# A change to a kernel

A Trainium2 kernel in raw Bass. Each change is traced through the code before it is run; then its result is given, and at the end why.

## The inputs

From the reference program:

~~~python
D_MODEL = 1024
BATCH = 1
SEQ = 128
DEPTH = 2
DEC_BATCH = 1
DEC_SEQ = 256
PAST_LEN = 128
GRID_W = 64
Q_BLOCK = 128
ROPE_THETA = 10000.0
RMS_EPS = 1e-6
LN_EPS = 1e-5
CONV_CH = D_MODEL // 2
CONV_WIDTH = 31
CONV_PAD = CONV_WIDTH // 2
HEAD_DIM = 64
GQA_HEADS = (D_MODEL // 2) // HEAD_DIM
GQA_KV_HEADS = 2
GQA_GROUP = GQA_HEADS // GQA_KV_HEADS
EVEN_SPLITS = [2 * CONV_CH, 2 * CONV_CH + GQA_HEADS * HEAD_DIM, 2 * CONV_CH + (GQA_HEADS + GQA_KV_HEADS) * HEAD_DIM]
EVEN_IN = 2 * CONV_CH + (GQA_HEADS + 2 * GQA_KV_HEADS) * HEAD_DIM
EVEN_OUT = CONV_CH + GQA_HEADS * HEAD_DIM
DIFF_HD = 64
DIFF_HEADS = (D_MODEL // 2) // (2 * DIFF_HD)
DIFF_W = DIFF_HEADS * 2 * DIFF_HD
LAMBDA_INIT = 0.8 - 0.6 * math.exp(-0.3 * 1)
MLA_HEADS = 8
MLA_NOPE = 64
MLA_ROPE = 32
MLA_QK = MLA_NOPE + MLA_ROPE
MLA_V = 64
MLA_Q_RANK = 256
MLA_KV_RANK = 128
ODD_SPLITS = [DIFF_W, 2 * DIFF_W, 3 * DIFF_W, 3 * DIFF_W + MLA_Q_RANK, 3 * DIFF_W + MLA_Q_RANK + MLA_KV_RANK]
~~~

The reference program's inputs, by name, type and shape:

~~~text
x_prompt: float32 [1, 128, 1024]
x_sample: float32 [1, 256, 1024]
cache_l0_gqa_k: float32 [1, 128, 2, 64]
cache_l0_gqa_v: float32 [1, 128, 2, 64]
cache_l1_diff_k: float32 [1, 128, 4, 2, 64]
cache_l1_diff_v: float32 [1, 128, 4, 128]
cache_l1_mla_ckv: float32 [1, 128, 128]
cache_l1_mla_krope: float32 [1, 128, 32]
c: float32 [1, 1024]
c_ctx: float32 [1024]
l0_ada_w: float32 [1024, 6144]
l0_ada_b: float32 [6144]
l0_norm1_g: float32 [1024]
l0_norm2_g: float32 [1024]
l0_w_in: float32 [1024, 1792]
l0_conv_dw_w: float32 [31, 512]
l0_conv_dw_b: float32 [512]
l0_conv_ln_g: float32 [512]
l0_conv_ln_b: float32 [512]
l0_q_norm_g: float32 [64]
l0_k_norm_g: float32 [64]
l0_w_out: float32 [1024, 1024]
l0_ffn_w1: float32 [1024, 2816]
l0_ffn_w3: float32 [1024, 2816]
l0_ffn_w2: float32 [2816, 1024]
l1_ada_w: float32 [1024, 6144]
l1_ada_b: float32 [6144]
l1_norm1_g: float32 [1024]
l1_norm2_g: float32 [1024]
l1_w_in: float32 [1024, 1952]
l1_diff_q_norm_g: float32 [64]
l1_diff_k_norm_g: float32 [64]
l1_lambda_q1: float32 [64]
l1_lambda_k1: float32 [64]
l1_lambda_q2: float32 [64]
l1_lambda_k2: float32 [64]
l1_diff_subln_g: float32 [128]
l1_mla_q_a_norm_g: float32 [256]
l1_mla_w_qb: float32 [256, 768]
l1_mla_kv_a_norm_g: float32 [128]
l1_mla_w_kvb: float32 [128, 1024]
l1_mla_q_norm_g: float32 [96]
l1_mla_k_norm_g: float32 [96]
l1_w_out: float32 [1024, 1024]
l1_router_w: float32 [1024, 8]
l1_moe_w1: float32 [8, 1024, 1408]
l1_moe_w3: float32 [8, 1024, 1408]
l1_moe_w2: float32 [8, 1408, 1024]
~~~

## The kernel

This version passes the check below. Parts that the changes do not touch are left out, as marked.

~~~python
import math
from contextlib import ExitStack
import numpy as np
import concourse.bass as bass
from concourse import mybir
F32 = mybir.dt.float32
F32R = mybir.dt.float32r
U32 = mybir.dt.uint32
I32 = mybir.dt.int32
ACT = mybir.ActivationFunctionType
ALU = mybir.AluOpType
AX = mybir.AxisListType
P = 128
D = 1024
KD = D // P
NT = 3
TOK = NT * P
NC = 512
CT = NC // P
# ... lines 20 to 23 left out
COUT = CLEN - 2 * PAD
CONV = [2, 3, 1, 0]
AHEAD_CONV = 2
HD = 64
DIFF_W = 512
MLA_H, NOPE, ROPE, VD, QR, KVR = 8, 64, 32, 64, 256, 128
QK = NOPE + ROPE
LAMBDA_INIT = 0.8 - 0.6 * math.exp(-0.3 * 1)
NE = 8
FE = 1408
# ... lines 34 to 45 left out
CG = 32
NCG = P // CG
FRONT, EARLY, LATE = ADA // 3, ADA, 2 * ADA // 3
PREP_ASIDES = 2
# ... lines 50 to 55 stand in the diff
DOWN_ROWS = [(0, 4), (4, 8), (8, FT)]
UPS = 2 * len(UP_COLS)
HALF_UNITS = UPS + 2 * len(DOWN_ROWS)
GS = 4
# ... lines 60 to 69 left out
JOB_A, JOB_B, JOB_T = 4, 12, 5
JOB_GROUPS = [("u", 0), ("u", 1), ("u", 2), ("u", 3), ("d", 0), ("b", 0), ("b", 1), ("b", 2), ("d", 1),
              ("b", 3), ("b", 4), ("b", 5)]
JOB_BANK = [0, 1, 2, 3, 0, 2, 3, 0, 1, 2, 3, 1]
# ... lines 74 to 84 left out
C_IOTA, C_EPS = 898, 906
# ... lines 86 to 112 left out
def trunk_step(nc, A, out):
    ctx = ExitStack()
    with ctx:
        def sb(name, shape, dt=F32):
            return ctx.enter_context(nc.sbuf_tensor(name, shape, dt))
        def sem(name):
            return ctx.enter_context(nc.semaphore(name))
# ... lines 120 to 122 left out
        work = sb("work", [P, NT * FE])
# ... lines 124 to 134 left out
        stats = sb("stats", [P, 160])
# ... lines 136 to 149 left out
        def phase(*specs):
            with ExitStack() as own:
                return [own.enter_context(nc.sbuf_tensor(n, s, d)) for n, s, d in specs]
        cpad32, gains = phase(("cpad32", [P, KD, CG], F32), ("gains", [P, 1216], F32))
        raw_tail = sb("raw_tail", [P, 2048])
# ... lines 155 to 161 left out
        zd, qT1, kT1, PT1, cdk, cdv = phase(
            ("zd", [P, NT, 3 * DIFF_W], F32), ("qT1", [P, 4, TOK], F32), ("kT1", [P, 4, 4 * P], F32),
            ("PT1", [P, 2, TOK], F32), ("cdk", [P, DIFF_W], F32), ("cdv", [P, DIFF_W], F32))
# ... lines 165 to 171 left out
        jcst = hf[:, 0, 0:3 * P]
        xn = work[:, 0:NT * D].rearrange("p (t n) -> p t n", t=NT)
        gs = work[:, 0:GS * TOK].rearrange("p (b n) -> p b n", b=GS)
# ... lines 175 to 183 stand in the diff
        avg = cst[:, C_LN:C_LN + P]
        eps_rms = cst[:, C_EPS:C_EPS + 1]
        eps_ln = cst[:, C_EPS + 1:C_EPS + 2]
        G = {}
        at = 0
        for name, n in (("l0_q_norm_g", HD), ("l0_k_norm_g", HD), ("l1_diff_q_norm_g", HD),
                        ("l1_diff_k_norm_g", HD), ("l1_lambda_q1", HD), ("l1_lambda_k1", HD),
                        ("l1_lambda_q2", HD), ("l1_lambda_k2", HD), ("l1_diff_subln_g", P),
                        ("l1_mla_q_a_norm_g", QR), ("l1_mla_kv_a_norm_g", KVR),
                        ("l1_mla_q_norm_g", QK), ("l1_mla_k_norm_g", QK)):
            G[name] = gains[:, at:at + n]
            at += n
        V_N = {(0, 0): 0, (0, 1): 8, (1, 0): 16, (1, 1): 24}
        V_DWB, V_LNG, V_LNB = 32, 36, 40
        V_ADA = 44
        psA = [ctx.enter_context(nc.psum_tensor(f"psA{i}", [P, 512], F32)) for i in range(3)]
        psB = [ctx.enter_context(nc.psum_tensor(f"psB{i}", [P, 512], F32)) for i in range(3)]
        psT = [ctx.enter_context(nc.psum_tensor(f"psT{i}", [P, 512], F32)) for i in range(2)]
# ... lines 202 to 275 left out
        first = {}
        groups = {"A": 0, "B": 0, "T": 0}
        def takes(name, a=0, b=0, t=0):
            first[name] = dict(groups)
            groups["A"] += a
            groups["B"] += b
            groups["T"] += t
        takes("setup", t=2)
        for l in range(2):
            takes(("norm", l, 0), t=KD)
            if l == 0:
                takes("in0", a=CT, b=NT * QKV0 + CT)
                takes("prep0", t=4)
                takes("attend0", a=24, b=3, t=24 + NT)
                takes("lnorm", t=2)
            else:
# ... lines 292 to 301 stand in the diff
                takes("router", b=NT)
            if l == 0:
                takes(("ffn", l), a=FT * 2, b=(FT + 2 * NT) * 2)
            else:
                takes("tables", b=1)
                takes("tokens", a=2 * NT, b=2 * NT)
                takes("jobs")
# ... lines 309 to 322 left out
        psT_full, psT_free = sem("psT_full"), sem("psT_free")
# ... lines 324 to 328 left out
        state_out = sem("state_out")
# ... lines 330 to 334 left out
        root = sem("root")
        ms_ready = sem("ms_ready")
        xn_ready = sem("xn_ready")
        hT_hi = sem("hT_hi")
        hT_lo = sem("hT_lo")
        mod_part = sem("mod_part")
        z_ready = sem("z_ready")
# ... lines 342 to 347 stand in the diff
        comb_ready = sem("comb_ready")
        back_free = sem("back_free")
        gather_full = sem("gather_full")
# ... lines 351 to 381 left out
        H, at = {}, 0
# ... lines 383 to 429 left out
            if u < base["lat", 1]:
                return base["lat", 1] - 1
            return base["out", 1] - 1 if u < base["out", 1] else n_units - 1
# ... lines 433 to 441 stand in the diff
        def yv(c):
            return cpad[:, c, 0:TOK]
        def load_shape(h):
# ... lines 445 to 448 left out
        def raw_half(h):
            _, k0, k1, _, n = load_shape(h)
            i = h % RAW_SLOTS
            t = (raw[:, i * HSLOT:(i + 1) * HSLOT] if i < 4 else
                 gate_b[:, 0, :, :].rearrange("p c n -> p (c n)") if i == 4 else raw_tail)
# ... lines 454 to 548 left out
        def heads_of(prep, m):
            if prep == 0:
                z, heads, hd, sq = zq[:, m, 0:640], 10, HD, work[:, (1242, 2528)[m % 2]:(1242, 2528)[m % 2] + 640]
            elif prep == 1:
                z, heads, hd = zd[:, m % NT, m // NT * DIFF_W:(m // NT + 1) * DIFF_W], 8, HD
                sq = work[:, 1248 + m % 2 * DIFF_W:1248 + (m % 2 + 1) * DIFF_W]
            else:
                z, heads, hd = latent_tile(m), MLA_H, QK
                sq = scr[:, 256:1024] if ITEMS2.index(m) % 2 == 0 else hf[:, :, :].rearrange("p a b -> p (a b)")
            z, sq = (v.rearrange("p (h d) -> p h d", h=heads) for v in (z, sq))
# ... lines 559 to 618 left out
        def _(sp):
# ... lines 620 to 627 left out
            def load_in_order(a, b):
                for n in range(a, b):
# ... lines 630 to 633 left out
                    if order[n] == ("unit", base["out", 1] + 1):
                        sp.wait_ge(psT_free, first["attend2"]["T"])
# ... lines 636 to 696 left out
            sp.wait_ge(state_out, 16 * 6)
        @block.gpsimd
        def _(pool):
# ... lines 700 to 704 left out
            def gate_bias(l):
                for gate in range(2):
                    for c in range(2):
                        src = A[f"l{l}_ada_b"][(3 * gate + 2) * D:(3 * gate + 3) * D]
                        pool.dma_start(gate_b[:, gate, c, :], src.partition_broadcast(P)).then_inc(gate_bias_in, 16)
            def add(b):
                for j in range(YC):
                    for t in range(NT):
                        pool.wait_ge(psB_free, b + j * NT + t + 1)
                        dst = x[:, t, j * YN:(j + 1) * YN]
                        pool.tensor_tensor(dst, dst, ytmp[:, t, :], ALU.add).then_inc(x_added, 1)
            gate_bias(0)
            pool.wait_ge(psT_full, 2)
# ... lines 718 to 721 left out
            for n, (w, c) in enumerate(p_taps):
                if n == AHEAD_CONV * CW:
                    pool.wait_ge(z_ready, 1)
                    pool.dma_start(out[2].rearrange("b s h d -> (b s) (h d)"), zq[:, 0, 512:640]).then_inc(state_out, 16)
                    pool.dma_start(out[3].rearrange("b s h d -> (b s) (h d)"), zq[:, 0, 640:768]).then_inc(state_out, 16)
# ... lines 727 to 729 left out
                if w > 1:
                    pool.wait_ge(conv_chain_p, adds_before(p_taps.index((w - 1, c)) + 1))
                pool.tensor_tensor(yc[:, c, :], yc[:, c, :], tap_product(n), ALU.add).then_inc(conv_chain_p, 1)
# ... lines 733 to 736 left out
            for n in range(2):
                for t, dst in add_half(n):
                    pool.wait_ge(*((psA_free, oa + t + 1) if n == 0 else (psB_free, ob + t + 1)))
                    pool.tensor_tensor(dst, dst, yff[:, t, :], ALU.add).then_inc(x_added, 1)
            for e in range(2):
                for n in range(2):
                    for t, dst in add_half(n):
                        pool.wait_ge(psB_free, down_group(e, n, t) + 1)
                        pool.tensor_tensor(dst, dst, yff[:, t, :], ALU.add).then_inc(x_added, 1)
# ... lines 746 to 750 left out
            pool.wait_ge(state_out, 32)
            pool.wait_ge(z_ready, Z1 + NT + 1)
            pool.wait_ge(psB_free, first["in1"]["B"] + 24)
            pool.dma_start(out[4].rearrange("b s h j d -> (b s) (h j d)"), zd[:, 0, 512:1024]).then_inc(state_out, 16)
            pool.dma_start(out[5].rearrange("b s h d -> (b s) (h d)"), zd[:, 0, 1024:1536]).then_inc(state_out, 16)
            pool.wait_ge(state_out, 64)
            pool.wait_ge(z_ready, Z_LAT)
            pool.dma_start(out[6][0], zm[:, 0, QR:QR + KVR]).then_inc(state_out, 16)
            pool.dma_start(out[7][0], zm[:, 0, QR + KVR:416]).then_inc(state_out, 16)
            scaling = [0]
            def scale_link(ins):
                scaling[0] += 1
                ins.then_inc(pool_chain, 1)
                pool.wait_ge(pool_chain, 1 + scaling[0])
            for n, m in enumerate(ROTATED):
# ... lines 766 to 768 left out
                cos, sin = (cst[:, at + (t - 1) * ROPE:at + t * ROPE].unsqueeze(1).to_broadcast([P, MLA_H, ROPE])
# ... lines 770 to 772 left out
                if m >= NT:
                    gain = G["l1_mla_k_norm_g"][:, NOPE:QK].unsqueeze(1).to_broadcast([P, MLA_H, ROPE])
                    scale_link(pool.tensor_tensor(z, z, gain, ALU.mult))
                scale_link(pool.tensor_tensor(rot[:, :, 0:h], z[:, :, h:ROPE], sin[:, :, 0:h], ALU.mult))
                scale_link(pool.tensor_tensor(rot[:, :, h:ROPE], z[:, :, 0:h], sin[:, :, h:ROPE], ALU.mult))
# ... lines 778 to 783 stand in the diff
            def job(i, p):
                n = job_number(i, p)
                for c in range(2):
                    for t in range(NT):
                        pool.wait_ge(back_free, BACKS * n + BACKS + NT * c + t + 1)
                        pool.tensor_tensor(y_rows(t, c), y_rows(t, c), ytj[(NT * c + t) % 2],
                                           ALU.add).then_inc(y_added, 1)
# ... lines 791 to 797 left out
            pool.tensor_tensor(x[:, 0, DN:D], x[:, 0, DN:D], y_rows(0, 1), ALU.add).then_inc(x_done_p, 1)
        @block.scalar
        def _(act):
            chain = [0]
            def link(ins):
                chain[0] += 1
                ins.then_inc(act_chain, 1)
                act.wait_ge(act_chain, chain[0])
# ... lines 806 to 817 left out
            def table_of(function):
                tables[0] += 1
                act.activation(marks[0:1, tables[0]:tables[0] + 1], cst[0:1, 0:1], function)
            roots = [0]
            def square_root(o, i, scale, eps):
                roots[0] += 1
                act.wait_ge(ms_ready, roots[0])
                act.activation(o, i, ACT.Sqrt, scale=scale, bias=eps).then_inc(root, 1)
            norms = [0]
            def norm_sums():
# ... lines 828 to 837 left out
                for t in range(NT):
# ... lines 839 to 841 left out
                    act.activation(stats[:, 4 + t:5 + t], stats[:, 56 + t:57 + t], ACT.Sqrt, scale=1.0 / D,
                                   bias=stats[:, 60 + t:61 + t]).then_inc(sumsq, 1)
# ... lines 844 to 850 left out
            def feature(f):
# ... lines 852 to 854 left out
                act.wait_ge(psT_full, g + 1)
# ... lines 856 to 870 left out
            def o_split(a, t):
                k = otgroup(a, t)
                act.wait_ge(psT_full, k + 1)
                act.copy(hTh[:, ATT[a]["ft"]:ATT[a]["ft"] + 4, t * P:(t + 1) * P],
                         psT[k % 2][:, :].rearrange("p (f n) -> p f n", f=4)).then_inc(hT_hi, 1)
            taps = [0]
            def tap():
# ... lines 878 to 882 left out
                src, k = cpad[:, c, w:w + COUT], dww[:, w * CT + c:w * CT + c + 1]
                if w == 0:
                    act.wait_ge(psB_free, conv_group(CONV.index(c)) + 1)
# ... lines 886 to 889 left out
                act.mul(tap_product(n), src, k).then_inc(tap_made, 1)
# ... lines 891 to 895 left out
            def spread_out(d):
# ... lines 897 to 899 left out
                dst, src = spread_view(d)
                act.copy(dst, src).then_inc(spread_free, 1)
# ... lines 902 to 909 left out
            def attend(a):
                f = first[f"attend{a}"]
                table_of(ACT.Exp)
                for s in range(NS):
# ... lines 914 to 916 left out
                    if s >= 2:
                        act.wait_ge(psT_full, tgroup(a, s - 2) + 1)
                    act.activation(Pb[:, s % 2, 0:n], score_bank(s)[:, 0:n], ACT.Exp, scale=-1.0,
                                   bias=stats[:, 32 + s:33 + s],
                                   accum_out=stats[:, 64 + column(a, s):65 + column(a, s)]).then_inc(psA_free, 1)
# ... lines 922 to 926 left out
                    if a == 0 and s == OUT_SPLIT:
                        split_to(ou)
                    if a == 1 and s == LAT_SPLIT:
# ... lines 930 to 945 stand in the diff
                for e in range(2):
                    for j in range(HALF_UNITS):
                        step(fu + HALF_UNITS * e + j)
# ... lines 949 to 959 left out
            def qk_root(hd, heads, at=0):
                square_root(stats[:, RT + at:RT + at + heads], stats[:, SS + at:SS + at + heads], 1.0 / hd, eps_rms)
            act.wait_ge(c_in, 16 * 3)
            table_of(ACT.Silu)
# ... lines 964 to 987 left out
            def squares(prep, m):
                z, _, _, sq = heads_of(prep, m)
                if prep == 2 and m >= NT:
# ... lines 991 to 994 left out
                    act.copy(z[:, :, NOPE:QK], kr.unsqueeze(1).to_broadcast([P, MLA_H, ROPE])).then_inc(keys_part, 1)
                    key_copies[0] += 2
                    act.wait_ge(keys_part, key_copies[0])
                act.activation(sq, z, ACT.Square).then_inc(squares_made, 1)
            def transposed_in(g, dst):
                act.wait_ge(psT_full, g + 1)
                act.copy(dst, psT[g % 2][0:dst.shape[0], :].rearrange("p (f n) -> p f n", f=4)).then_inc(psT_free, 1)
# ... lines 1002 to 1054 left out
            act.activation(stats[:, 90:92], stats[:, 88:90], ACT.Exp).then_inc(lam_e, 1)
# ... lines 1056 to 1064 left out
            g0 = first["prep1"]["T"]
            act.wait_ge(psB_free, first["in1"]["B"] + 24)
            squares(1, 4)
            for q in range(3):
                k = first["latT"]["T"] + q
                act.wait_ge(psT_full, k + 1)
                dst = hTh[:, 4 + q, :] if q < 2 else ckvT(hTh)
                act.copy(dst, psT[k % 2][:, 0:TOK if q < 2 else 4 * P]).then_inc(hT_hi, 1)
            squares(1, 5)
            for n, (k, t) in enumerate(TURNS1):
                transposed_in(g0 + n, (qT1, kT1)[k][:, :, t * P:(t + 1) * P])
                if n in (0, 4):
                    qk_root(HD, 8)
            attend(1)
            for g in range(14):
                j = g // NT if g < 2 * NT else 2 + (g - 2 * NT) // 4
                step(base["lat", 1] + j)
                if g % 2:
                    b = first["lat"]["B"] + g
# ... lines 1084 to 1089 stand in the diff
                if g in (9, 11):
                    qk_root(QK, MLA_H, MLA_H * (g // 11))
            g0 = first["prep2"]["T"]
            act.wait_ge(psB_free, first["lat"]["B"] + 14)
            def turned_heads(p):
                m = TURNS2[p]
                t = m if m < NT else m - NT
                for half in range(2):
                    transposed_in(g0 + 2 * p + half,
                                  (qT2 if m < NT else kT2)[0:QK, 4 * half:4 * half + 4, t * P:(t + 1) * P])
# ... lines 1100 to 1115 left out
            act.activation(rt[:, 4:7], rt[:, 0:3], ACT.Exp).then_inc(logit_e, 1)
# ... lines 1117 to 1176 left out
            def transposed(half, n):
                for g in (2 * half, 2 * half + 1):
                    tiles = TURNS[g]
                    act.wait_ge(psT_full, first["jobs"]["T"] + g + 2 + JOB_T * n)
# ... lines 1181 to 1190 left out
        def _(pe):
# ... lines 1192 to 1220 left out
            def turn(l, w, f):
# ... lines 1222 to 1227 left out
                last.then_inc(psT_full, 1)
# ... lines 1229 to 1297 left out
            def attend(a):
                cfg, f = ATT[a], first[f"attend{a}"]
                for i in range(NS + 2):
# ... lines 1301 to 1306 left out
                    if 1 <= i <= NS:
# ... lines 1308 to 1311 left out
                        for k in range(len(keys_of(s // 8))):
                            last = pe.transpose(psT[g % 2][:, k * P:(k + 1) * P],
                                                Pb[:, s % 2, k * P:(k + 1) * P], ident)
                        last.then_inc(psT_full, 1)
                    if i >= 2:
# ... lines 1317 to 1322 left out
                        vs = cfg["head"](s)[2]
                        for k, v in enumerate(vs):
                            last = pe.matmul(pv_bank(m)[:, c:c + cfg["n"]], cfg["PT"][:, s % 2, k * P:(k + 1) * P],
# ... lines 1326 to 1340 stand in the diff
                wh, wl = by_k(hi_of(u), u), by_k(lo_of(u), u)
                pe.wait_ge(lo_ready, u + 1)
                for t in tiles:
# ... lines 1344 to 1363 left out
            def average(n):
# ... lines 1365 to 1367 left out
                src = yc if n == 0 else cpad
# ... lines 1369 to 1371 left out
                last.then_inc(psT_full, 1)
# ... lines 1373 to 1416 left out
            pe.transpose(psB[0][:, 0:2 * KD], stage_c[:, :], ident[0:2 * KD, 0:2 * KD]).then_inc(c_turned, 1)
# ... lines 1418 to 1442 left out
            for d in range(FRONT):
# ... lines 1444 to 1448 left out
                if d == 1:
                    pe.wait_ge(const_in, 16 * 12)
                    pe.transpose(psT[0][:, 0:108], stage[0:108, :], ident[0:108, 0:108]).then_inc(psT_full, 1)
                    pe.transpose(psT[1][:, 0:CW * CT], stage_w[0:CW * CT, :],
                                 ident[0:CW * CT, 0:CW * CT]).then_inc(psT_full, 1)
# ... lines 1454 to 1481 left out
            for t in range(NT):
# ... lines 1483 to 1486 left out
                last.then_inc(psT_full, 1)
# ... lines 1488 to 1496 left out
            for t in range(4):
                src = zq[:, t, 512:640] if t < 3 else ck0[:, :]
# ... lines 1499 to 1520 left out
            for q in range(3):
                free_t(g0 + q)
                for t in range(3 if q < 2 else 4):
                    src = cckv[:, :] if t == 3 else zm[:, t, q * P:(q + 1) * P]
# ... lines 1525 to 1528 left out
            for n, (k, t) in enumerate(TURNS1):
# ... lines 1530 to 1532 left out
                for j in range(4):
                    if t == NT:
                        src = cdk[:, j * P:(j + 1) * P]
                    else:
                        src = zd[:, t, k * DIFF_W + j * P:k * DIFF_W + (j + 1) * P]
# ... lines 1538 to 1549 left out
            for n in range(14):
                pe.wait_ge(*item_ready(TURNS2[n // 2]))
                free_t(g0 + n)
                for j in range(4):
                    h = n % 2 * 4 + j
                    src = latent_tile(TURNS2[n // 2])[:, h * QK:(h + 1) * QK]
# ... lines 1556 to 1587 left out
            def gather(m, n, pieces=range(4)):
# ... lines 1589 to 1591 left out
                for q in of_pieces(pieces):
                    if q >= 2:
                        pe.wait_ge(gather_free, q - 1 + KD * m)
                    src = (toks_h, toks_l)[q // 4]
# ... lines 1596 to 1608 left out
            def bank_free(b, n):
                before = next(g % JOB_B for g in range(b - 1 + JOB_B, b - 1, -1) if JOB_BANK[g % JOB_B] == JOB_BANK[b])
# ... lines 1611 to 1615 left out
            def products(h, n, stat):
                m, k0, k1, c0, cols = load_shape(h)
                wh, wl = (half_of(w, h).rearrange("p (k n) -> p k n", k=k1 - k0) for w in (Wh, Wl))
                q, half = h % 4, h // 8
# ... lines 1620 to 1683 left out
        def _(dve):
            chain = [0]
            def link(ins):
                chain[0] += 1
                ins.then_inc(dve_chain, 1)
                dve.wait_ge(dve_chain, chain[0])
# ... lines 1690 to 1697 left out
            asked, lows = [0], [0]
            def ask_root(ins):
                ins.then_inc(ms_ready, 1)
                asked[0] += 1
                dve.wait_ge(root, asked[0])
            def low(dst, src, hi):
                lows[0] += 1
                dve.wait_ge(hT_hi, lows[0])
                dve.tensor_tensor(dst, src, hi.bitcast(F32), ALU.subtract).then_inc(hT_lo, 1)
            def mods(l, w):
# ... lines 1708 to 1712 left out
                gain = vecs[:, V_N[l, w]:V_N[l, w] + KD].unsqueeze(2).to_broadcast([P, KD, 2])
                dve.scalar_tensor_tensor(out=scale[:, :, :], in0=mod[:, 2 * w + 1, :, :], scalar=1.0, in1=gain,
                                         op0=ALU.add, op1=ALU.mult).then_inc(mods_ready, 1)
            def front_mods(p):
                dve.wait_ge(spread_free, 2 * p + 2)
                f = slice(2 * p, 2 * p + 2)
                for k in range(2):
                    at = V_ADA + k * KD + 2 * p
                    part = mod[:, k, f, :]
                    ins = dve.tensor_tensor(part, part, vecs[:, at:at + 2].unsqueeze(2).to_broadcast([P, 2, 2]), ALU.add)
                    link(ins)
                at = V_N[0, 0] + 2 * p
                dve.scalar_tensor_tensor(out=scale[:, f, :], in0=mod[:, 1, f, :], scalar=1.0,
                                         in1=vecs[:, at:at + 2].unsqueeze(2).to_broadcast([P, 2, 2]),
                                         op0=ALU.add, op1=ALU.mult).then_inc(mods_ready, 1)
            norms = [0]
            def norm(l, w):
                n, g0 = norms[0], first["norm", l, w]["T"]
                norms[0] += 1
                if n == 3:
                    dve.wait_ge(state_out, 96)
                for t in range(NT):
                    dve.wait_ge(sumsq, NT * n + t + 1)
                    link(dve.reciprocal(stats[:, 28 + t:29 + t], stats[:, 4 + t:5 + t]))
                    ins = dve.tensor_scalar(xn[:, t, :], x[:, t, :], stats[:, 28 + t:29 + t], None, ALU.mult)
                    if t < NT - 1:
                        link(ins)
                ins.then_inc(xn_ready, 1)
# ... lines 1741 to 1750 left out
            def sums_item(prep, m, at=0):
                _, heads, _, sq = heads_of(prep, m)
                dve.wait_ge(squares_made, PREP_AT[prep] + (ITEMS2.index(m) if prep == 2 else m) + 1)
                dve.tensor_reduce(stats[:, SS + at:SS + at + heads], sq, AX.X, ALU.add).then_inc(ms_ready, 1)
                asked[0] += 1
                return asked[0]
            def rms_item(prep, m):
                dve.wait_ge(root, sums_item(prep, m))
# ... lines 1759 to 1761 left out
            def rms_heads(z, heads, hd):
                sq = scr[:, 0:heads * hd].rearrange("p (h d) -> p h d", h=heads)
# ... lines 1764 to 1791 left out
            def tap():
                if taps[0] < CW:
                    w, c = taps[0], CONV[3]
                    src, k = cpad[:, c, w:w + COUT], dww[:, w * CT + c:w * CT + c + 1]
                    if w == 0:
                        ins = dve.tensor_scalar(yc[:, c, :], src, k, vecs[:, V_DWB + c:V_DWB + c + 1],
                                                ALU.mult, ALU.add)
                    else:
                        dve.wait_ge(conv_chain, taps[0])
                        ins = dve.scalar_tensor_tensor(out=yc[:, c, :], in0=src, scalar=k, in1=yc[:, c, :],
                                                       op0=ALU.mult, op1=ALU.add)
                    ins.then_inc(conv_chain, 1)
                    taps[0] += 1
            def gate_out(d):
# ... lines 1806 to 1809 left out
                dst, src = spread_view(d)
                dve.tensor_tensor(dst, src, dst, ALU.add).then_inc(spread_free, 1)
# ... lines 1812 to 1818 left out
            def attend(a):
                cfg, f = ATT[a], first[f"attend{a}"]
                per = cfg["per"]
                for i in range(NS + 2):
# ... lines 1823 to 1830 left out
                    if 1 <= i <= NS:
# ... lines 1832 to 1834 left out
                        dve.wait_ge(psT_full, g + 1)
                        if s >= 2:
                            dve.wait_ge(*pv_signal(a, s - 2))
                        dve.tensor_copy(cfg["PT"][:, s % 2, 0:n], psT[g % 2][:, 0:n]).then_inc(psT_free, 1)
# ... lines 1839 to 1842 left out
                    if a == 2 and i - 1 in LAST_SPLITS:
                        split_to(base["out", 1] + LAST_SPLITS[i - 1])
                    if i >= 2:
# ... lines 1846 to 1854 stand in the diff
                lows[0] += 1
                dve.wait_ge(hT_hi, lows[0])
                link(dve.tensor_tensor(hTl[:, c, t * P:(t + 1) * P],
                                       psT[k % 2][:, :].rearrange("p (f n) -> p f n", f=4),
                                       hTh[:, c, t * P:(t + 1) * P].bitcast(F32), ALU.subtract))
                nothing().then_inc(psT_free, 1)
                nothing().then_inc(hT_lo, 1)
            def cfg_ft(a):
                return ATT[a]["ft"]
            def rows_ready(a, m):
                cfg, f = ATT[a], first[f"attend{a}"]
                per, n = cfg["per"], cfg["n"]
                t = m * per // 8
                g = f["B"] + m
                dve.wait_ge(psB_full, g + 1)
                dve.wait_ge(psA_free, f["A"] + (m + 1) * per)
# ... lines 1871 to 1878 stand in the diff
                    dve.wait_ge(psB_free, g + 1)
                    nothing().then_inc(o_ready, 1)
                    return
# ... lines 1882 to 1904 stand in the diff
                    dve.wait_ge(x_added, n - 2)
                dve.wait_ge(psB_full, g + 1)
                gb = gate_b[:, 0, 0 if t == 0 else 1, j * YN:(j + 1) * YN]
# ... lines 1908 to 1947 left out
            dve.wait_ge(psT_full, 2)
            dve.tensor_copy(vecs[:, :], psT[0][:, 0:108]).then_inc(psT_free, 1)
# ... lines 1950 to 1952 left out
            def gated_value(n):
# ... lines 1954 to 1956 left out
                for at, tok, w in CSEG:
                    ins = dve.tensor_tensor(cpad[:, CONV[n], at:at + w], psB[g % 3][:, tok:tok + w],
# ... lines 1959 to 1961 left out
                ins.then_inc(psB_free, 1)
# ... lines 1963 to 1977 left out
            dve.wait_ge(gains_in, 16 * len(G))
# ... lines 1979 to 1998 left out
            dve.wait_ge(psT_full, g + 1)
            for c in range(CT):
                ins = dve.tensor_tensor(yc[:, c, :], yc[:, c, :], psT[g % 2][:, 0:COUT], ALU.subtract)
                if c < CT - 1:
                    link(ins)
            ins.then_inc(psT_free, 1)
            dve.wait_ge(psT_free, g + 1)
            for c in range(CT):
                ins = dve.tensor_tensor(cpad[:, c, 0:COUT], yc[:, c, :], yc[:, c, :], ALU.mult)
                if c < CT - 1:
                    link(ins)
            ins.then_inc(ln_in, 1)
            g += 1
            dve.wait_ge(psT_full, g + 1)
            link(dve.tensor_copy(hf[:, 0, 0:P], psT[g % 2][:, 0:P]))
            dve.tensor_copy(hf[:, 0, P:TOK], psT[g % 2][:, 2 * PAD + P:COUT]).then_inc(psT_free, 1)
# ... lines 2015 to 2026 left out
            dve.wait_ge(state_out, 32)
            ffn()
            for n, (q, k) in enumerate((("l1_lambda_q1", "l1_lambda_k1"), ("l1_lambda_q2", "l1_lambda_k2"))):
                link(dve.tensor_tensor(scr[:, 0:HD], G[q], G[k], ALU.mult))
                ins = dve.tensor_reduce(stats[:, 88 + n:89 + n], scr[:, 0:HD], AX.X, ALU.add)
                if n == 0:
                    link(ins)
            ins.then_inc(lam_in, 1)
            dve.wait_ge(x_added, 18)
            norm(1, 0)
            def item1(m):
                t = m % NT
                z = rms_item(1, m)
                if m < NT:
                    scaled(z, 8, HD, 0, G["l1_diff_q_norm_g"], -(HD ** -0.5))
                else:
                    scaled(z, 8, HD, 0, G["l1_diff_k_norm_g"])
                (rope(z, 8, HD, t, C_COS, C_SIN) if t else nothing()).then_inc(z_ready, 1)
                dve.wait_ge(z_ready, Z1 + m + 1)
            for j in range(8):
# ... lines 2047 to 2050 left out
                if j in (1, 2):
                    at, n, name = ((0, QR, "l1_mla_q_a_norm_g"), (QR, KVR, "l1_mla_kv_a_norm_g"))[j - 1]
                    z = zm[:, :, at:at + n]
                    rms_heads(z, NT, n)
                    scaled(z, NT, n, 0, G[name])
                    if j == 2:
                        nothing().then_inc(z_ready, 1)
                if j == 3:
# ... lines 2059 to 2064 stand in the diff
                    dst = zd[:, t, (j - 2) * 256:(j - 1) * 256] if j >= 2 else (
                        zm[:, t, 0:256] if j == 0 else zm[:, t, 256:416])
                    columns_out(u, first["in1"]["B"] + NT * j + t, dst)
                if j == 0:
                    step(u)
            dve.wait_ge(psB_free, first["in1"]["B"] + 24)
            g0 = first["latT"]["T"]
            for q in range(3):
# ... lines 2073 to 2076 left out
                dve.wait_ge(hT_hi, lows[0])
                link(dve.tensor_tensor(dst, psT[g % 2][:, 0:n], hi.bitcast(F32), ALU.subtract))
                nothing().then_inc(psT_free, 1)
                nothing().then_inc(hT_lo, 1)
# ... lines 2081 to 2086 stand in the diff
            link(dve.tensor_tensor(gq[:, 0:NOPE], gq[:, 0:NOPE], gk[:, 0:NOPE], ALU.mult))
            def latent_item(p):
                m, at, more = ITEMS2[p], MLA_H * (p % 2), None
                z = heads_of(2, m)[0]
                link(dve.reciprocal(stats[:, RC + at:RC + at + MLA_H], stats[:, RT + at:RT + at + MLA_H]))
# ... lines 2092 to 2094 left out
                if m < NT:
                    link(dve.tensor_tensor(z, z, gq.unsqueeze(1).to_broadcast([P, MLA_H, QK]), ALU.mult))
                elif m not in ROTATED:
                    zr = z[:, :, NOPE:QK]
                    link(dve.tensor_tensor(zr, zr, gk[:, NOPE:QK].unsqueeze(1).to_broadcast([P, MLA_H, ROPE]),
# ... lines 2100 to 2102 left out
            for g in range(14):
                j = g // NT if g < 2 * NT else 2 + (g - 2 * NT) // 4
                step(base["lat", 1] + j)
                if g % 2:
                    dve.wait_ge(lat_out, g // 2 + 1)
# ... lines 2108 to 2113 stand in the diff
                    dve.wait_ge(root, request)
                    request = latent_item(0)
            dve.wait_ge(psB_free, b0 + 14)
            for p in range(1, 7):
                dve.wait_ge(root, request)
                request = latent_item(p)
            attend(2)
# ... lines 2121 to 2156 left out
            def choose(e, n, start, p):
                if isinstance(e, int):
                    src = slot[:, :, e]
                else:
                    src = slot[:, :, bass.ds(e, 1)].rearrange("p t e -> p (t e)")
                dve.tensor_scalar(slot_e[:, p or 0, :], src, start, None, ALU.subtract).then_inc(place_ready, 1)
                dve.wait_ge(place_ready, n + 1)
                for t in range(NT):
                    ins = dve.tensor_scalar(pick[:, t, chosen(p)], jcst[:, 2 * P:3 * P], slot_e[:, p or 0, t:t + 1],
                                            None, ALU.is_equal)
                    ins.then_inc(pick_ready if t == NT - 1 and p != 0 else pick_part, 1)
# ... lines 2168 to 2178 left out
            def turned(half, n):
# ... lines 2180 to 2196 left out
            def job(i, p):
# ... lines 2198 to 2208 left out
                for h in range(LOADS):
# ... lines 2210 to 2212 left out
                    if h == 2:
                        dve.wait_ge(psT_full, f["T"] + 1 + JOB_T * n)
                        dve.tensor_copy(pickT[:, :], psT[0][:, 0:TOK]).then_inc(psT_free, 1)
                    if h == 4:
                        dve.wait_ge(back_free, BACKS * n + BACKS)
                        src = comb[:, :, e] if p is not None else comb[:, :, bass.ds(e, 1)].rearrange("p t e -> p (t e)")
                        dve.tensor_copy(comb_e[:, :], src).then_inc(comb_ready, 1)
# ... lines 2220 to 2258 left out
            for c in range(2):
# ... lines 2260 to 2263 left out
                dve.tensor_tensor(x[:, 1:NT, cols], x[:, 1:NT, cols], yq[:, :, cols], ALU.add).then_inc(x_done_q, 1)
                if c == 0:
                    link(dve.tensor_tensor(y_rows(0, 0), y_rows(0, 0), gate_b[:, 1, 0, cols], ALU.mult))
                    dve.tensor_tensor(x[:, 0, cols], x[:, 0, cols], y_rows(0, 0), ALU.add).then_inc(x_done_q, 1)
_OUTS = [(1, P, D), (1, 2 * P, D), (1, P, 2, HD), (1, P, 2, HD), (1, P, 4, 2, HD), (1, P, 4, 2 * HD),
         (1, P, KVR), (1, P, ROPE)]
def kernel(**inputs):
# ... lines 2271 to 2276 left out
    A = {n[3:]: nc.dram_tensor(n, a.shape, mybir.dt.from_np(a.dtype), kind="ExternalInput").ap()
# ... lines 2278 to 2282 left out
~~~

## The check

Each version is built for the chip and then run in the instruction-level simulator with its race detector on. The run must end, and the outputs must be finite and agree with the reference within bounds. A version can fail by a data race, a semaphore race, a deadlock, NaN or inf, wrong values, a read of memory that it has not written, or a refusal by the build. The simulator fills memory that was never written with NaN and refuses most reads of bytes that still belong to an earlier tile.

## Change 1, to the kernel above

~~~diff
--- before.py
+++ after.py
@@ -50,6 +50,7 @@
 LATE_FROM = 6
 LAT_SPLIT = 23
 LAST_SPLITS = {12: 0, 18: 1}
+DIFF_AT = (4, 7, 10)
 OUT_SPLIT = 23
 AHEAD = S - 1
 UP_COLS = [(c, min(c + 2 * P, FE)) for c in range(0, FE, 2 * P)]
@@ -175,9 +176,9 @@
         yff = work[:, GS * TOK:GS * TOK + NT * DN].rearrange("p (b n) -> p b n", b=NT)
         zm = work[:, 0:NT * 416].rearrange("p (t n) -> p t n", t=NT)
         osb = work[:, 1248:1760]
-        od = work[:, 1760:2016]
         Pb = work[:, 2784:3552].rearrange("p (b n) -> p b n", b=2)
         otok = work[:, 3552:4064]
+        odiff = raw_tail[:, 0:NT * DIFF_W].rearrange("p (t n) -> p t n", t=NT)
         ysil = work[:, 0:CT * TOK].rearrange("p (c n) -> p c n", c=CT)
         ytmp = scr[:, 0:3 * YN].rearrange("p (b n) -> p b n", b=3)
         ident = cst[:, C_ID:C_ID + P]
@@ -292,10 +293,10 @@
                 takes("in1", b=24)
                 takes("latT", t=3)
                 takes("prep1", t=7)
-                takes("attend1", a=24, b=6, t=24 + NT)
+                takes("attend1", a=24, b=6, t=24)
                 takes("lat", b=14)
                 takes("prep2", t=14)
-                takes("attend2", a=24, b=3, t=24 + NT)
+                takes("attend2", a=24, b=3, t=24 + 2 * NT)
             takes(("out", l), **(dict(b=NT * YC) if l else dict(a=NT, b=NT)))
             takes(("norm", l, 1), t=KD)
             if l == 1:
@@ -342,6 +343,8 @@
         bias_ready = sem("bias_ready")
         pv_done = sem("pv_done")
         o_ready = sem("o_ready")
+        diff_scaled = sem("diff_scaled")
+        diff_ready = sem("diff_ready")
         x_added = sem("x_added")
         ln_in = sem("ln_in")
         ln_out = sem("ln_out")
@@ -433,9 +436,14 @@
         def otile_at(t):
             return 8 * t + 12
         def tgroup(a, s):
-            return first[f"attend{a}"]["T"] + s + sum(otile_at(t) <= s for t in range(NT - 1))
+            turned = sum(otile_at(t) <= s for t in range(NT - 1)) if a != 1 else 0
+            if a == 2:
+                turned += sum(at <= s for at in DIFF_AT)
+            return first[f"attend{a}"]["T"] + s + turned
         def otgroup(a, t):
-            f = first[f"attend{a}"]["T"]
+            if a == 1:
+                return first["attend2"]["T"] + DIFF_AT[t] + t
+            f = first[f"attend{a}"]["T"] + (NT if a == 2 else 0)
             return f + otile_at(t) + t if t < NT - 1 else f + 8 * NT + NT - 1
         def ckvT(h):
             return h[:, 6:8, :].rearrange("p a b -> p (a b)")[:, 0:4 * P]
@@ -778,6 +786,13 @@
                 scale_link(pool.tensor_tensor(z, z, cos, ALU.mult))
                 pool.tensor_tensor(z, z, rot, ALU.add).then_inc(turned_in, 1)
                 pool.wait_ge(turned_in, n + 1)
+            pool.wait_ge(diff_scaled, 1)
+            for t in range(NT):
+                o = odiff[:, t, :].rearrange("p (h d) -> p h d", h=4)
+                r = stats[:, 4 * t:4 * t + 4].unsqueeze(2).to_broadcast([P, 4, P])
+                gain = G["l1_diff_subln_g"].unsqueeze(1).to_broadcast([P, 4, P])
+                scale_link(pool.tensor_tensor(o, o, r, ALU.mult))
+                pool.tensor_tensor(o, o, gain, ALU.mult).then_inc(diff_ready, 1)
             add(first["out", 1]["B"])
             pool.wait_ge(hT_lo, H["norm3"] + KD)
             pool.dma_start(jcst[:, :], A["job_consts"]).then_inc(jcst_in, 16)
@@ -930,16 +945,14 @@
                         split_to(base["lat", 1] + 1)
                     if a == 2 and s in LAST_SPLITS:
                         split_to(base["out", 1] + LAST_SPLITS[s])
-                    if a == 1 and s % 4 == 1 and s > 4:
-                        square_root(stats[:, 12:14], stats[:, 10:12], 1.0 / P, eps_rms)
-                        table_of(ACT.Exp)
-                    if s in (otile_at(0), otile_at(1)):
+                    if a != 1 and s in (otile_at(0), otile_at(1)):
                         o_split(a, s // 8 - 1)
-                if a == 1:
-                    square_root(stats[:, 12:14], stats[:, 10:12], 1.0 / P, eps_rms)
+                    if a == 2 and s in DIFF_AT:
+                        o_split(1, DIFF_AT.index(s))
                 for k in range(NS - 2, NS):
                     asides_after(a, k)
-                o_split(a, NT - 1)
+                if a != 1:
+                    o_split(a, NT - 1)
             def ffn():
                 table_of(ACT.Silu)
                 act.wait_ge(state_out, 32)
@@ -1084,6 +1097,8 @@
                     act.wait_ge(psB_full, b + 1)
                     dst = lat_columns(g)
                     act.copy(dst, psB[b % 3][:, 0:dst.shape[-1]]).then_inc(lat_out, 1)
+                if g == 3:
+                    square_root(stats[:, 144:156], stats[:, 0:12], 1.0 / P, eps_rms)
                 if g in (5, 7):
                     act.wait_ge(psB_free, first["lat"]["B"] + 2 * NT)
                     squares(2, ITEMS2[g // 7])
@@ -1326,15 +1341,22 @@
                                              v, start=(k == 0), stop=(k == len(vs) - 1))
                         last.then_inc(pv_signal(a, s)[0], 1)
                         aside(a, s)
-                    if i in (otile_at(0), otile_at(1)):
+                    if a != 1 and i in (otile_at(0), otile_at(1)):
                         o_transpose(a, i // 8 - 1)
-                o_transpose(a, NT - 1)
+                    if a == 2 and i in DIFF_AT:
+                        o_transpose(1, DIFF_AT.index(i))
+                if a != 1:
+                    o_transpose(a, NT - 1)
             def o_transpose(a, t):
                 g = otgroup(a, t)
-                pe.wait_ge(o_ready, NT * a + t + 1)
+                if a == 1:
+                    pe.wait_ge(diff_ready, t + 1)
+                else:
+                    pe.wait_ge(o_ready, NT * (a // 2) + t + 1)
+                o = odiff[:, t, :] if a == 1 else otok
                 free_t(g)
                 for k in range(4):
-                    last = pe.transpose(psT[g % 2][:, k * P:(k + 1) * P], otok[:, k * P:(k + 1) * P], ident)
+                    last = pe.transpose(psT[g % 2][:, k * P:(k + 1) * P], o[:, k * P:(k + 1) * P], ident)
                 last.then_inc(psT_full, 1)
             def out_part(n, r, tiles=range(NT)):
                 u = ou + 2 * r + n
@@ -1846,9 +1868,12 @@
                         gates_after(a, i - 2)
                     if i >= 2 and (i - 2) % per == per - 1:
                         rows_ready(a, (i - 2) // per)
-                    if i in (otile_at(0), otile_at(1)):
+                    if a != 1 and i in (otile_at(0), otile_at(1)):
                         o_low(a, i // 8 - 1)
-                o_low(a, NT - 1)
+                    if a == 2 and i in DIFF_AT:
+                        o_low(1, DIFF_AT.index(i))
+                if a != 1:
+                    o_low(a, NT - 1)
             def o_low(a, t):
                 k = otgroup(a, t)
                 c = slice(cfg_ft(a), cfg_ft(a) + 4)
@@ -1871,8 +1896,8 @@
                 link(dve.reciprocal(stats[:, 16:16 + per], stats[:, 64 + m * per:64 + (m + 1) * per]))
                 r = stats[:, 16:16 + per].unsqueeze(2).to_broadcast([P, per, n])
                 src = pv_bank(m)[:, :].rearrange("p (h d) -> p h d", h=per)
-                if NT * a + t >= 1 and (a != 1 or m % 2 == 0):
-                    pa, pt = divmod(NT * a + t - 1, NT)
+                if a != 1 and a + t >= 1:
+                    pa, pt = (a, t - 1) if t else (0, NT - 1)
                     dve.wait_ge(psT_full, otgroup(pa, pt) + 1)
                 if a != 1:
                     dve.tensor_tensor(otok.rearrange("p (h d) -> p h d", h=per), src, r, ALU.mult).then_inc(psB_free, 1)
@@ -1882,23 +1907,17 @@
                 o4 = osb.rearrange("p (h j d) -> p h j d", h=2, j=2)
                 dve.tensor_tensor(osb.rearrange("p (h d) -> p h d", h=per), src, r, ALU.mult).then_inc(psB_free, 1)
                 dve.wait_ge(psB_free, g + 1)
-                o2 = od.rearrange("p (h d) -> p h d", h=2)
+                o2 = odiff[:, t, m % 2 * 256:(m % 2 + 1) * 256].rearrange("p (h d) -> p h d", h=2)
                 link(dve.scalar_tensor_tensor(out=o2, in0=o4[:, :, 1, :], scalar=stats[:, 92:93], in1=o4[:, :, 0, :],
                                               op0=ALU.mult, op1=ALU.add))
                 sq = scr[:, 0:256].rearrange("p (h d) -> p h d", h=2)
                 link(dve.tensor_tensor(sq, o2, o2, ALU.mult))
-                ask_root(dve.tensor_reduce(stats[:, 10:12], sq, AX.X, ALU.add))
-                link(dve.reciprocal(stats[:, 14:16], stats[:, 12:14]))
-                link(dve.scalar_tensor_tensor(out=o2, in0=o2, scalar=1.0 - LAMBDA_INIT,
-                                              in1=stats[:, 14:16].unsqueeze(2).to_broadcast([P, 2, P]),
-                                              op0=ALU.mult, op1=ALU.mult))
-                half = m % 2
-                ins = dve.tensor_tensor(otok[:, half * 256:(half + 1) * 256].rearrange("p (h d) -> p h d", h=2), o2,
-                                        G["l1_diff_subln_g"].unsqueeze(1).to_broadcast([P, 2, P]), ALU.mult)
-                if half == 1:
-                    ins.then_inc(o_ready, 1)
+                ins = dve.tensor_reduce(stats[:, 2 * m:2 * m + 2], sq, AX.X, ALU.add)
+                if m < 2 * NT - 1:
+                    link(ins)
                 else:
-                    link(ins)
+                    ins.then_inc(ms_ready, 1)
+                    asked[0] += 1
             def gated(g, t, j, y0):
                 n = y0 + NT * j + t
                 if n - 2 > 0:
@@ -2059,6 +2078,8 @@
                     dve.wait_ge(lam_e, 1)
                     link(dve.tensor_tensor(stats[:, 93:94], stats[:, 91:92], stats[:, 90:91], ALU.subtract))
                     link(dve.tensor_scalar(stats[:, 92:93], stats[:, 93:94], -LAMBDA_INIT, None, ALU.add))
+                    g_sub = G["l1_diff_subln_g"]
+                    link(dve.tensor_scalar(g_sub, g_sub, 1.0 - LAMBDA_INIT, None, ALU.mult))
                 if j in ITEM_AT:
                     item1(ITEM_AT[j])
                 for t in range(NT):
@@ -2081,6 +2102,7 @@
             item1(4)
             item1(5)
             attend(1)
+            diff_root = asked[0]
             dve.wait_ge(state_out, 64)
             b0 = first["lat"]["B"]
             gq, gk = G["l1_mla_q_norm_g"], G["l1_mla_k_norm_g"]
@@ -2108,6 +2130,9 @@
                     nothing().then_inc(psB_free, 1)
                 else:
                     columns_out(base["lat", 1] + j, b0 + g, lat_columns(g))
+                if g == 5:
+                    dve.wait_ge(root, diff_root)
+                    dve.reciprocal(stats[:, 0:12], stats[:, 144:156]).then_inc(diff_scaled, 1)
                 if g == 8:
                     request = sums_item(2, ITEMS2[0])
                 if g == 10:
~~~

### Trace

1. Hunks in order.
   - `DIFF_AT = (4, 7, 10)` is a new constant.
   - `od` goes. `odiff` is new: `raw_tail[:, 0:1536]` as [P, 3, 512].
   - `takes`: attend1 t 27→24, attend2 t 27→30.
   - Semaphores `diff_scaled` and `diff_ready` are added.
   - `tgroup` and `otgroup` are renumbered over the two psT banks.
   - Pool: three scale-and-gain passes over `odiff`, reading `stats[0:12]` and `G["l1_diff_subln_g"]`.
   - ACT: roots leave attend1, `o_split(1, t)` moves into attend2, and one root `stats[0:12]`→`stats[144:156]` is added at g == 3.
   - PE: `o_transpose(1, t)` reads `odiff` in attend2.
   - DVE: `o_low(1, t)` moves likewise. `rows_ready` writes `odiff` and `stats[2m:2m+2]`.
   - DVE: `g_sub` is scaled by 1-LAMBDA_INIT at j == 3, `diff_root` is recorded, and a reciprocal is added at g == 5.

2. psT group numbers. In attend(2) PE issues transpose s = i-1 at trip i, then the extra turns.
   - By the end of i = 4, s = 0..3 are out, so the next group is 4; `otgroup(1,0)` = 4+0. `tgroup(2,4)` = 4+1 = 5.
   - At i = 7, seven s and one extra give 8; `otgroup(1,1)` = 7+1.
   - At i = 10: 10+2 = 12, matching.
   - At i = 12: 12+3 = 15; `otgroup(2,0)` = 3+12+0.
   - At i = 20: 20+4 = 24; the formula gives 3+20+1.
   - Last: 3+24+2 = 29, and `takes` gives 30.
   - Attend1 uses s only, 24 groups. Closed.

3. `o_ready`. Attend0 gives 1..3, attend1 now gives none, attend2 gives 4..6. PE waits `NT * (a // 2) + t + 1`, which is 1..3 and then 4..6. The `otok` guard for a=2, t=0 waits on `otgroup(0, 2)`, the last reader. Closed.

4. `ms_ready`/`root`. The six requests of attend1 become one, on m = 5, with `asked[0] += 1`.
   - ACT takes one root at g == 3, before its prep2 roots at g 9 and 11.
   - DVE waits `root` for `diff_root` at g == 5, before asking for prep2 at g == 8.
   - m = 0..4 are linked, and m = 5 carries `ms_ready`.
   - The reciprocal overwrites `stats[0:12]` only after ACT's read has been signalled by `root`. Pool reads after `diff_scaled`.
   - Columns 144..155 lie inside the 160; the values of SS, RT and RC are left out. No conflict is visible.

5. `hT_hi`/`hT_lo`. ACT does splits 1,0 / 1,1 / 1,2 at s = 4, 7, 10, then 2,0 at 12. DVE does the same order at i = 4, 7, 10, 12, through the running `lows` count. Totals are unchanged. Can ACT stall at s = 4? PE's turn at i = 4 needs `diff_ready` 1 from Pool, and Pool's passes precede `add(...)` and need only DVE's g == 5 and its rotations. No cycle.

6. Pool operands. `o`, `r` and `gain` are SBUF, and GpSimd touches no PSUM. The first multiply is linked before the second reads it. `diff_ready` covers PE's read. Legal.

7. Who else owns the bytes of `odiff`? `phase` returns from inside `with ExitStack() as own`, so its tensors are released as it returns. The line `cpad32, gains = phase(("cpad32", [P, KD, CG], F32), ("gains", [P, 1216], F32))` is followed directly by `raw_tail = sb("raw_tail", [P, 2048])`. The released space is the next to be given out, which is what `phase` is for: overlays of different lifetimes. `cpad32` is 8*32 = 256 words, and `gains` is 1216 words, at offsets 256..1471. `raw_tail` is 2048 words from offset 0. So `raw_tail` lies over all of `gains`. This worked before because the printed use of `raw_tail` is the load slot i == 5 in `raw_half`, for the expert loads, when the gains are dead.

8. Offsets inside `raw_tail`, from the `G` loop. Eight entries of 64 reach 512.
   - `l1_diff_subln_g` at gains 512..639 is raw_tail 768..895.
   - `l1_mla_q_a_norm_g` is 896..1151.
   - `l1_mla_kv_a_norm_g` is 1152..1279.
   - `l1_mla_q_norm_g` is 1280..1375.
   - `l1_mla_k_norm_g` is 1376..1471.

   `odiff` tile 0 is 0..511, tile 1 is 512..1023, tile 2 is 1024..1535.

9. `rows_ready(1, m)` by hand, with t = m*4//8.
   - m = 0 writes 0..255.
   - m = 3 (t = 1, half 1) writes 768..1023, over the subln gain.
   - m = 5 (t = 2, half 1) writes 1280..1535, over the MLA q and k head gains.

   Are they still read afterwards? Yes. After `attend(1)`, DVE runs `link(dve.tensor_tensor(gq[:, 0:NOPE], gq[:, 0:NOPE], gk[:, 0:NOPE], ALU.mult))`. `latent_item` then multiplies every query tile by `gq`, and Pool reads `G["l1_mla_k_norm_g"][:, NOPE:QK]`. All of these now see attention outputs. The `gq` product also lands in 1280..1343, corrupting head 2 of `odiff` tile 2.

10. Pool's own passes. For t = 0 the `gain` operand reads 768..895, which holds head 2 of tile 1's output, not the subln weights. For t = 1 the output covers its own gain operand. The scaling of `g_sub` at j == 3 came before the overwrite and is lost. The values stay finite: they are attention differences and products. NaN has no evident source.

11. Is there also a race? Pool's tile 2 pass writes 1024..1535 after `diff_scaled` and its rotations, while DVE's `latent_item(p)`, called for p up to 6, reads `gq` for query tiles and the rope part of `gk` for key tiles that are not rotated. Pool waits for no later DVE item. Whether an item that reads `gq` or `gk` follows the last rotated one depends on `ITEMS2` and `ROTATED`, which are left out. A race is possible, not shown.

12. Could a raw load hit `odiff` early? The wait before the slot-5 load is in left-out lines, so nothing is claimed.

13. Weighing. Counts, psT groups and roots all close. The overlay of `raw_tail` on `gains` makes the MLA query gain and the sub-layer gain wrong on every schedule, by far more than rounding. The unordered Pool write against DVE gain reads is the second candidate. The forecast is finite wrong values, resting on `phase` releasing its space to the next allocation.

Verdict before the run: it gives wrong values (chance of passing: 12 in 100).

### Result

The version read memory that it had not written, or went out of bounds.

~~~text
RuntimeError: Attempt to read data for sbuf tensor cpad32 (id: 36) accessed memory that's potentially conflicting with
  - raw_tail (line 118, 
~~~

## Trying a fix

The message reports a read of `cpad32` that conflicts with `raw_tail`; its remainder is cut. Step 7 places `cpad32` at words 0..255 and `gains` at 256..1471 of `raw_tail`. The change's `odiff` starts at word 0, so `rows_ready(1, 0)` writes over all of `cpad32`. Its later reader, likely an `aside` product, is left out. The same slip covers live gains, as steps 8 to 10 count. A repair must spare `cpad32`, the subln gain, `gq` and the rope half of `gk`. Beyond `cpad32`, 1792 words remain: 1536 for `odiff` and 256 for those gains. They fit if the query-key gain product precedes `attend(1)`, because `gk[:, 0:NOPE]` is then dead. Widening `gains` to 1792 words stays within the 2048 words that `raw_tail` already takes.

~~~diff
--- before.py
+++ after.py
@@ -152,5 +152,5 @@
             with ExitStack() as own:
                 return [own.enter_context(nc.sbuf_tensor(n, s, d)) for n, s, d in specs]
-        cpad32, gains = phase(("cpad32", [P, KD, CG], F32), ("gains", [P, 1216], F32))
+        cpad32, gains = phase(("cpad32", [P, KD, CG], F32), ("gains", [P, 1792], F32))
         raw_tail = sb("raw_tail", [P, 2048])
         stage_c, stage, stage_w, arow = phase(("stage_c", [2 * KD, P], F32), ("stage", [P, P], F32),
@@ -179,5 +179,5 @@
         Pb = work[:, 2784:3552].rearrange("p (b n) -> p b n", b=2)
         otok = work[:, 3552:4064]
-        odiff = raw_tail[:, 0:NT * DIFF_W].rearrange("p (t n) -> p t n", t=NT)
+        odiff = gains[:, 0:NT * DIFF_W].rearrange("p (t n) -> p t n", t=NT)
         ysil = work[:, 0:CT * TOK].rearrange("p (c n) -> p c n", c=CT)
         ytmp = scr[:, 0:3 * YN].rearrange("p (b n) -> p b n", b=3)
@@ -190,7 +190,9 @@
         for name, n in (("l0_q_norm_g", HD), ("l0_k_norm_g", HD), ("l1_diff_q_norm_g", HD),
                         ("l1_diff_k_norm_g", HD), ("l1_lambda_q1", HD), ("l1_lambda_k1", HD),
-                        ("l1_lambda_q2", HD), ("l1_lambda_k2", HD), ("l1_diff_subln_g", P),
+                        ("l1_lambda_q2", HD), ("l1_lambda_k2", HD),
                         ("l1_mla_q_a_norm_g", QR), ("l1_mla_kv_a_norm_g", KVR),
-                        ("l1_mla_q_norm_g", QK), ("l1_mla_k_norm_g", QK)):
+                        ("l1_mla_k_norm_g", QK), ("l1_mla_q_norm_g", QK), ("l1_diff_subln_g", P)):
+            if name == "l1_mla_k_norm_g":
+                at = NT * DIFF_W - NOPE
             G[name] = gains[:, at:at + n]
             at += n
@@ -2081,4 +2083,6 @@
                     g_sub = G["l1_diff_subln_g"]
                     link(dve.tensor_scalar(g_sub, g_sub, 1.0 - LAMBDA_INIT, None, ALU.mult))
+                    gq, gk = G["l1_mla_q_norm_g"], G["l1_mla_k_norm_g"]
+                    link(dve.tensor_tensor(gq[:, 0:NOPE], gq[:, 0:NOPE], gk[:, 0:NOPE], ALU.mult))
                 if j in ITEM_AT:
                     item1(ITEM_AT[j])
@@ -2107,5 +2111,4 @@
             b0 = first["lat"]["B"]
             gq, gk = G["l1_mla_q_norm_g"], G["l1_mla_k_norm_g"]
-            link(dve.tensor_tensor(gq[:, 0:NOPE], gq[:, 0:NOPE], gk[:, 0:NOPE], ALU.mult))
             def latent_item(p):
                 m, at, more = ITEMS2[p], MLA_H * (p % 2), None
~~~

`odiff` takes gains 0..1535, which are raw_tail 256..1791. The key gain's rope part starts at 1536, the query gain at 1568 and the subln gain at 1664, ending at 1792. Everything underneath has had its last printed use before `attend(1)`, and `cpad32` stays whole. Risks are left-out code that relies on the old order or width of `gains`, and a slot-5 load that is not held behind the turns of `odiff` in `attend(2)`. The arithmetic favours passing. Chance of passing: 72 in 100.

The patched version passed the check.

The run confirms that the placement of `odiff` was the fault and that 1792 words of `gains` fit; the patched version was not run on a chip. The patch cures the overlap, adds no wait and gives up no part of the change. The wider `gains`, the new order and the earlier product were not tested apart. The `aside` product as reader of `cpad32` is a guess at left-out lines. The slot-5 load, whose wait stands in left-out lines, still shares these bytes; that it comes after the turns of `odiff` rests on the run, not on printed code.

## Why change 1 failed

The deciding rule comes from the check's statement: the simulator refuses most reads of bytes that hold another tile's data. `phase` closes its `ExitStack` before it returns, so its tensors keep their names but no longer their space. Before the change, the printed use of `raw_tail` was load slot 5 of `raw_half`, and its left-out waits presumably held the load until the old data was dead.

A chip would be harmed (not run). The code puts attention output over `cpad32`, which the message shows is still read, and by the same allocation order the printed `gains` reads after `attend(1)` would also see overwritten bytes.

The trace in hindsight. Steps 7 to 10 found the overlay, but step 13 classed it wrongly. Step 10 says "The values stay finite" and step 13 "The forecast is finite wrong values", assuming the simulator would let the stale read through. The check says it "refuses most reads of bytes that still belong to an earlier tile", and `gains` and `raw_tail` are separate tensors, so even the trace's own reads of `G[...]` pointed to a refused read.

No step asked who still reads `cpad32`, although steps 7 and 9 hold both ranges needed. Step 9 went straight to the gains. Their tensor is first hit at m = 1, and the first entry that is still read afterwards is hit at m = 3.

The offsets in steps 8 and 9 recount correctly. The possible race of step 11 is absent from the patched version, where `odiff` ends at word 1535 of `gains` and the later reads of `gq` and of the rope half of `gk` start at 1536 or above.

To carry over. When a change gives an existing buffer an earlier use, list every tensor whose released bytes it reuses and find the last read of each. If one is read after the new write, the simulator refuses most such reads, so forecast its refusal first and wrong values only for a read that it lets through.
